# A change to a kernel

A Trainium2 kernel in Tile. Each change is traced through the code before it is run; then its result is given, and at the end why.

## The inputs

From the reference program:

~~~python
D_MODEL = 1024
BATCH = 1
SEQ = 512
DEPTH = 2
DEC_BATCH = 1
DEC_SEQ = 1024
PAST_LEN = 128
HEAD_DIM = 64
GRID_W = 64
A_HEADS = 8
A_KV_HEADS = 2
A_ROPE_THETA = 10000.0
A_Q_BLOCK = 128
B_HEADS = 8
B_PATTERNS = ((128, 1), (512, 4), (2048, 16))
B_ROPE_THETA = 500000.0
B_ROPE_DIMS = HEAD_DIM // 4
B_Q_BLOCK = 64
C_HEADS = 12
C_WIN_H = 8
C_WIN_W = 16
D_GROUPS = 4
D_GROUP_DIM = 64
A_WIDTH = A_HEADS * HEAD_DIM
A_KV_WIDTH = A_KV_HEADS * HEAD_DIM
B_WIDTH = B_HEADS * HEAD_DIM
C_WIDTH = C_HEADS * HEAD_DIM
D_WIDTH = D_GROUPS * D_GROUP_DIM
AB_SPLITS = (A_WIDTH, A_KV_WIDTH, A_KV_WIDTH, A_WIDTH, B_WIDTH, B_WIDTH, B_WIDTH, B_WIDTH)
AB_IN = sum(AB_SPLITS)
AB_OUT = A_WIDTH + B_WIDTH
CD_SPLITS = (C_WIDTH, C_WIDTH, C_WIDTH, C_WIDTH, D_WIDTH, D_WIDTH)
CD_IN = sum(CD_SPLITS)
CD_OUT = C_WIDTH + D_WIDTH
N_EVEN = (DEPTH + 1) // 2
N_ODD = DEPTH // 2
EPS = 1e-6
NEG_INF = -1e30
kernel_name = 'hybrid_bidir_encoder_two_groups'
_drawn_inputs = setup_inputs
def setup_inputs(seed: int = 0) -> dict:
    key = jax.random.key(seed)
    ks = jax.random.split(key, 16)
    f32 = jnp.float32
    d = D_MODEL
    return {
        'x_prompt': jax.random.normal(ks[0], (BATCH, SEQ, d), f32),
        'x_sample': jax.random.normal(ks[1], (DEC_BATCH, DEC_SEQ, d), f32),
        'c_prompt': jax.random.normal(ks[2], (BATCH, d), f32),
        'c_sample': jax.random.normal(ks[3], (DEC_BATCH, d), f32),
        'pre_g': 1.0 + 0.1 * jax.random.normal(ks[4], (DEPTH, d), f32),
        'post_g': 1.0 + 0.1 * jax.random.normal(ks[5], (DEPTH, d), f32),
        'ada_w': 0.3 * d ** -0.5 * jax.random.normal(ks[6], (DEPTH, d, 3 * d), f32),
        'ada_b': 0.01 * jax.random.normal(ks[7], (DEPTH, 3 * d), f32),
        'w_in_ab': d ** -0.5 * jax.random.normal(ks[8], (N_EVEN, d, AB_IN), f32),
        'w_out_ab': AB_OUT ** -0.5 * jax.random.normal(ks[9], (N_EVEN, AB_OUT, d), f32),
        'qn_a': 1.0 + 0.1 * jax.random.normal(ks[10], (N_EVEN, HEAD_DIM), f32),
        'kn_a': 1.0 + 0.1 * jax.random.normal(ks[11], (N_EVEN, HEAD_DIM), f32),
        'w_in_cd': d ** -0.5 * jax.random.normal(ks[12], (N_ODD, d, CD_IN), f32),
        'w_out_cd': CD_OUT ** -0.5 * jax.random.normal(ks[13], (N_ODD, CD_OUT, d), f32),
        'rpb_c': 0.1 * jax.random.normal(ks[14], (N_ODD, C_HEADS, 2 * C_WIN_H - 1, 2 * C_WIN_W - 1), f32),
        'lin_d': D_WIDTH ** -0.5 * jax.random.normal(ks[15], (N_ODD, D_WIDTH, D_WIDTH), f32),
    }
def setup_inputs(seed=0):
    import zlib
    import numpy as np
    out = dict(_drawn_inputs(seed))
    spreads = {}
    factors = {'ada_b': 3.288, 'qn_a': 8.0, 'kn_a': 8.0, 'rpb_c': 8.0}
    for name, (base, spread) in spreads.items():
        noise = np.random.default_rng([zlib.crc32(name.encode()), seed]).standard_normal(out[name].shape)
        drawn = base * np.exp(spread * noise) if base else spread * noise
        out[name] = __import__('jax').numpy.asarray(drawn.astype(out[name].dtype))
    for name, factor in factors.items():
        out[name] = (out[name] * factor).astype(out[name].dtype)
    return out
~~~

## The kernel

This version passes the check below. Parts that the changes do not touch are left out, as marked.

~~~python
from contextlib import ExitStack
import numpy as np
import concourse.bass as bass
import concourse.tile as tile
from concourse import mybir
from concourse._compat import with_exitstack
from concourse.masks import make_identity
F32 = mybir.dt.float32
F32R = mybir.dt.float32r
AF = mybir.ActivationFunctionType
ALU = mybir.AluOpType
AX = mybir.AxisListType
PSUM = bass.MemoryType.PSUM
DRAM = bass.MemoryType.DRAM
P = 128
D = 1024
KC = D // P
HD = 64
EPS = 1e-6
# ... lines 20 to 28 stand in the diff
class Group:
    def __init__(self, name, idx, S, u0):
        self.name, self.idx, self.S = name, idx, S
        self.NT = S // P
        self.U = S // 512
        self.u0 = u0
        self.n = S // 4
        self.hf = self.n // P
        self.rows = S // GRID
        self.nhalf = self.rows // 8
def groups():
    return [Group("s", 1, 1024, 0), Group("p", 0, 512, 2)]
def rope(pos, dim, theta):
    inv = (np.float32(theta) ** (-np.arange(0, dim, 2, dtype=np.float32) / np.float32(dim))).astype(np.float32)
    ang = pos.astype(np.float32)[:, None] * inv[None, :]
    return np.cos(ang).astype(np.float32), np.sin(ang).astype(np.float32)
def constants():
    c = {}
    for g in groups():
        S = g.S
        p = np.arange(S)
        t = 4 * (P * (p // 512) + p % P) + p % 512 // P
        cr, sr = rope(t // GRID, HD // 2, 10000.0)
        cc, sc = rope(t % GRID, HD // 2, 10000.0)
        cb, sb = rope(t, HD // 4, 500000.0)
        tab = np.concatenate([cr, cr, cc, cc, -sr, sr, -sc, sc, cb, cb, -sb, sb], 1)
        c["rope_" + g.name] = tab.reshape(g.NT, P, 160).transpose(1, 0, 2)
        H = S // 2
        k = np.arange(S)
        norm = 0.5 / np.sqrt(S * 64.0)
        cs = np.cos(2 * np.pi * ((np.arange(H)[:, None] * k[None, :]) % S) / S) * norm
        sn = -np.sin(2 * np.pi * ((np.arange(H)[:, None] * k[None, :]) % S) / S) * norm
        sn[0] = np.cos(np.pi * k) * norm
        b = np.arange(S).reshape(S // 512, 8, 4, 16).transpose(0, 2, 1, 3).reshape(-1)
        c["dft_" + g.name] = np.concatenate([cs, sn], 0)[:, b]
# ... lines 64 to 71 left out
    with np.errstate(divide="ignore"):
        cls = np.where(cnt > 0, np.log(np.maximum(cnt, 1e-9)), BIG)
    c["mask_b"] = np.concatenate([F0, J1, J0, J1, J0, L1, cls], 1)
    rr, jj = np.arange(P) // 16, np.arange(P) % 16
    mc = []
    for h in range(2):
        r0 = np.clip(8 * h + rr - 4, 0, 8)[:, None]
        kr = 4 * h + np.arange(12)[None, :]
        mc.append(np.where((kr >= r0) & (kr < r0 + 8), 0.0, BIG))
    for i in (0, 1, 3):
        c0 = np.clip(16 * i + jj - 8, 0, GRID - 16)[:, None]
        kc = 16 * i - 8 + np.arange(32)[None, :]
        mc.append(np.where((kc >= c0) & (kc < c0 + 16), 0.0, BIG))
    c["mask_c"] = np.concatenate(mc, 1)
    q = np.arange(64)
    ang = 2 * np.pi * ((q[:, None] * q[None, :]) % 64) / 64
    bd = np.zeros((2, P, P))
    for s in (0, 64):
        bd[0, s:s + 64, s:s + 64] = np.cos(ang)
        bd[1, s:s + 64, s:s + 64] = np.sin(ang)
    c["chan"] = bd.transpose(1, 0, 2)
    return {k: np.ascontiguousarray(v.astype(np.float32)) for k, v in c.items()}
class Body:
    def __init__(self, ctx, tc, aps, outs, dbg=None):
        self.ctx, self.tc, self.nc = ctx, tc, tc.nc
        self.a, self.o = aps, outs
        self.G = groups()
# ... lines 99 to 104 stand in the diff
    def mm(self, out, l, r, start, stop):
        self.nc.tensor.matmul(out, l, r, start=start, stop=stop, skip_group_check=True)
    def tr(self, out, in_):
        k = in_.shape[0]
        self.nc.tensor.transpose(out, in_, self.ident[:k, :k])
    def rsqrt(self, pool, ss, scale, w, name):
        nc = self.nc
        t = pool.tile([P, w], F32, tag="rs_t", name=name + "t", bufs=3)
        nc.vector.tensor_scalar(t, ss, scale, EPS, op0=ALU.mult, op1=ALU.add)
        r = pool.tile([P, w], F32, tag="rs_r", name=name + "r", bufs=4)
        nc.gpsimd.tensor_tensor(r, t, self.mhalf[:, :w], op=ALU.pow)
        return r
    def setup(self):
        nc, tc, ctx = self.nc, self.tc, self.ctx
        self.cp = cp = ctx.enter_context(tc.tile_pool(name="const", bufs=1))
        self.ps = ps = ctx.enter_context(tc.tile_pool(name="ps", bufs=2, space=PSUM))
        self.dr = dr = ctx.enter_context(tc.tile_pool(name="dr", bufs=1, space=DRAM))
        self.ident = cp.tile([P, P], F32, name="ident")
        make_identity(nc, self.ident)
        self.mhalf = cp.tile([P, 8], F32, name="mhalf")
        nc.vector.memset(self.mhalf, -0.5)
# ... lines 126 to 133 stand in the diff
        nc.vector.scalar_tensor_tensor(t2, th, 1.0, cT, op0=ALU.add, op1=ALU.mult)
        self.sc = cp.tile([P, KC, 32], F32, name="sc")
        nc.vector.memset(self.sc, 0.0)
        nc.vector.tensor_scalar_mul(self.sc[:, :, 0:2], t2.rearrange("p g j -> p j g"), 0.5)
        self.sel = cp.tile([P, 2], F32, name="sel")
        nc.vector.tensor_add(self.sel, self.ident[:, 0:2], self.ident[:, 32:34])
        nc.vector.tensor_add(self.sel, self.sel, self.ident[:, 64:66])
        nc.vector.tensor_add(self.sel, self.sel, self.ident[:, 96:98])
        self.adb = cp.tile([P, 2, 3, KC], F32, name="adb")
        self.x1 = {}
        for g in self.G:
            for h in range(g.hf):
                self.x1[g.name, h] = dr.tile([512, D], F32, name=f"x1_{g.name}{h}")
        self.modd = [dr.tile([2, D], F32, name=f"mod{l}") for l in range(2)]
        self.mod = cp.tile([P, 2, 2, KC, 2], F32, name="mod")
    def pD(self, name):
        return self.ps.tile([P, 512], F32, tag="D", name=name, bufs=DB)
# ... lines 151 to 156 left out
    def adaln(self, l, c, tag="x", slots=XB):
        nc, pool = self.nc, self.sb
        o = c * 512
        row, col = o // D, o % D
        aw = self.a["ada_w"][l].rearrange("(p j) e -> p j e", p=P)
        ps = self.pD(f"ada{l}{c}")
        for j in range(0, KC, 2):
            wt = pool.tile([P, 2, 512], F32, tag=tag, name=f"aw{l}{c}{j}", bufs=slots)
            self.dma(wt, aw[:, j:j + 2, o:o + 512])
            for k in range(2):
                q = 32 * ((j + k) % 4)
                self.nc.tensor.matmul(ps[q:q + 32, :], self.sc[:, j + k, :], wt[:, k], start=(j < 4), stop=(j >= 4),
                                      tile_position=(0, q), skip_group_check=True)
        parts = pool.tile([P, 2, 512], F32, tag="sp", name=f"mod{l}{c}", bufs=SPB)
        nc.scalar.copy(parts[:, 0], ps)
        if row == 2:
            mt = parts[0:2, 1]
            b = pool.tile([2, 2, 512], F32, tag="sp", name=f"mob{l}{c}", bufs=SPB)
            self.dma(b[:, 0], self.a["ada_b"][l:l + 1, o:o + 512].to_broadcast([2, 512]))
            self.dma(b[:, 1], self.a["post_g"][l:l + 1, col:col + 512].to_broadcast([2, 512]))
            po = self.pD(f"adg{l}{c}")[0:2]
            self.mm(po, self.sel, parts[:, 0], True, True)
            nc.vector.tensor_add(mt, po, b[:, 0])
            nc.vector.tensor_mul(mt, mt, b[:, 1])
            self.dma(self.modd[l][:, col:col + 512], mt)
            return
        pt = self.pD(f"adt{l}{c}")[:, 0:8].rearrange("p (k g) -> p k g", g=2)
        for k in range(4):
            self.mm(pt[:, k], parts[:, 0, k * P:(k + 1) * P], self.sel, True, True)
        ks = slice(4 * (c % 2), 4 * (c % 2) + 4)
        mod = self.mod[:, l, row, ks, :]
        nc.vector.tensor_add(mod, pt, self.adb[:, l, row, ks].unsqueeze(2).to_broadcast([P, 4, 2]))
        if row == 1:
            nc.vector.scalar_tensor_tensor(mod, mod, 1.0, self.adb[:, l, 2, ks].unsqueeze(2).to_broadcast([P, 4, 2]),
                                           op0=ALU.add, op1=ALU.mult)
    def gate_row(self, l, g, nm):
        t = self.sb.tile([P, D], F32, tag="row", name="row" + nm, bufs=RB)
        self.dma(t, self.modd[l][g.idx:g.idx + 1, :].to_broadcast([P, D]))
# ... lines 195 to 203 left out
    def operand(self, nm, c):
        return (self.sb.tile([P, 2, 512], F32R, tag="hh", name=f"hh{nm}{c}", bufs=HB),
                self.sb.tile([P, 2, 512], F32R, tag="hl", name=f"hl{nm}{c}", bufs=HB))
    def s1_norm(self, l, u, ys=None):
# ... lines 208 to 210 left out
        for j in range(4):
            i = 4 * gu + j
            nm = f"{l}{u}{j}"
            if ys:
                x = ys[j]
            else:
                x = pool.tile([P, D], F32, tag="x", name="x" + nm, bufs=XB)
# ... lines 218 to 224 left out
            r = self.rsqrt(pool, s1, 1.0 / D, 1, "r" + nm)
            nc.vector.tensor_scalar_mul(x, x, r)
            xs.append(x)
# ... lines 228 to 233 left out
    def s1_part(self, l, u, xs, H, n, pts={}, classes=False, alloc=None):
        nc = self.nc
        g, _ = self.unit_of[u]
        for c in range(len(H[0]), len(H[0]) + n):
            hh, hl = self.operand(f"{l}{u}", c)
            for e in range(2):
# ... lines 240 to 246 left out
                if e == 0:
                    nc.scalar.activation(tv, pt, AF.Identity, scale=scale, bias=shift)
                    nc.vector.tensor_copy(hh[:, e], t)
                    nc.vector.tensor_sub(hl[:, e], t, hh[:, e])
                else:
                    nc.vector.tensor_scalar(tv, pt, scale, shift, op0=ALU.mult, op1=ALU.add)
                    nc.scalar.copy(hh[:, e], t)
                    nc.gpsimd.tensor_sub(hl[:, e], t, hh[:, e])
            H[0].append(hh)
            H[1].append(hl)
    def s1(self, l, u):
        H = [], []
        self.s1_part(l, u, self.s1_norm(l, u), H, 4)
        return H
    def s1_steps(self, l, u, ys=None):
        H, xs = ([], []), self.s1_norm(l, u, ys)
        return H, lambda n: self.s1_part(l, u, xs, H, n, classes=ys is not None, alloc=(self.pT, self.pS))
    def w_pair(self, shape, name):
        self.wn += 1
        if self.wx and self.wn % (WB + WX) >= WB:
            pool, tag, bufs = self.wx, "wx", WX
        else:
            pool, tag, bufs = self.sb, "w", WB
        return [pool.tile(shape, F32R, tag=tag + x, name=f"w{x}{name}", bufs=bufs) for x in "hl"]
    def load_w(self, src, name, dve=()):
        nc, pool = self.nc, self.sb
        nc_ = src.shape[1]
        v = src.rearrange("(k p) c -> p k c", p=P)
        his, los = [], []
        for c in range(KC // 2):
            st = pool.tile([P, 2, nc_], F32, tag="ws", name=f"ws{name}{c}", bufs=WSB)
            self.dma(st, v[:, 2 * c:2 * c + 2, :])
            hi, lo = self.w_pair([P, 2, nc_], f"{name}{c}")
            nc.scalar.copy(hi, st)
            (nc.vector if c in dve else nc.gpsimd).tensor_sub(lo, st, hi)
            his.append(hi)
            los.append(lo)
        return his, los
# ... lines 285 to 291 stand in the diff
            rh, rl = his[k // 2][:, k % 2, :], los[k // 2][:, k % 2, :]
            self.mm(ps[:, t], lh, rh, n == 0, False)
            self.mm(ps[:, t], lh, rl, False, False)
            self.mm(ps[:, t], ll, rh, False, k == KC - 1)
    def chan_gemm(self, ps, H, w, c, blocks=False):
        hh, hl = H
        his, los = w
        o = ps.rearrange("p (i r j) -> p i r j", r=8, i=4) if blocks else ps
        for k in range(KC):
            lh, ll = (t[k // 2][:, k % 2, c * P:(c + 1) * P] for t in (his, los))
            rh, rl = (t[k // 2][:, k % 2, :] for t in (hh, hl))
            if blocks:
                rh, rl = (t.rearrange("p (r i j) -> p i r j", r=8, i=4) for t in (rh, rl))
            self.mm(o, lh, rh, k == 0, False)
            self.mm(o, lh, rl, False, False)
            self.mm(o, ll, rh, False, k == KC - 1)
    def spill_hl(self, ps, dst, u, scale, nm, classes=False):
        nc = self.nc
        st = self.sb.tile([P, 2, 512], F32R, tag="sp", name="sp" + nm, bufs=SPB)
# ... lines 311 to 322 left out
    def spill_v(self, ps, nh, dsts, nm):
        nc = self.nc
        st = self.sb.tile([P, 2, nh, P], F32R, tag="sp", name="vst" + nm, bufs=SPB)
# ... lines 326 to 332 left out
    def spill_v1(self, ps, nm):
        st = self.sb.tile([P, 2, 512], F32, tag="sp", name="vst" + nm, bufs=SPB)[:, :, 0:256]
        self.nc.scalar.mul(st, ps, 0.5)
        return st
    def spill_gate(self, ps, dst, nm):
        nc = self.nc
        st = self.sb.tile([P, 2, 512], F32, tag="sp", name="gt" + nm, bufs=SPB)
# ... lines 340 to 342 left out
    def qk_a(self, ps, nh, tab, dst, nm):
        nc, pool = self.nc, self.l0
# ... lines 345 to 362 left out
    def qk_b(self, ps, nh, tab, dst, nm):
        nc, pool = self.nc, self.l0
# ... lines 365 to 373 left out
    def scratch0(self):
        dr = self.dr
        self.qd, self.kd, self.vd, self.gd, self.md = {}, {}, {}, {}, {}
        for g in self.G:
            n = g.name
            for p in range(8):
                self.qd[0, n, p] = dr.tile([2, P, g.S], F32R, name=f"q0{n}{p}")
            for p in [0, 4, 5, 6, 7]:
                self.kd[0, n, p] = dr.tile([2, P, g.S], F32R, name=f"k0{n}{p}")
            self.vd[0, n, "a"] = dr.tile([g.S, 2, P], F32R, name=f"va0{n}")
            for q in range(2):
                self.vd[0, n, q] = dr.tile([g.S, 256], F32, name=f"vb0{n}{q}")
            for l in range(2):
                for u in range(g.U):
                    for k in range(KC):
# ... lines 389 to 399 stand in the diff
            self.rope_b(g)
        if kind == "kva":
            self.rope_a(g, 1)
        elif kind == "qa0":
            self.rope_a(g, 0)
        for u in us:
            self.s2_0_unit(Hs[u], u, w, typ, q, f"{kind}{u}")
    def s2_0_unit(self, H, u, w, typ, q, nm):
        pool = self.l0
        g, gu = self.unit_of[u]
        n = g.name
        if typ in ("ga", "gb"):
            for c in range(2):
                ps = self.pD(f"g{nm}{c}")
                self.chan_gemm(ps, H, w, c)
                self.flush()
                p = 2 * q + c + (4 if typ == "gb" else 0)
# ... lines 417 to 419 left out
        for jp in range(2):
            i = 4 * gu + 2 * jp
            ps = self.pD(f"t{nm}{jp}").rearrange("p (t c) -> p t c", t=2)
            self.tok_gemm(ps, H, w, jp)
            if jp == FLUSH:
                self.flush()
            if typ == "vb":
                dst = self.vd[0, n, q].rearrange("(r a) d -> r a d", r=4)[2 * jp:2 * jp + 2, P * gu:P * gu + P]
                self.dma(dst.rearrange("t p d -> p t d"), self.spill_v1(ps, f"{nm}{jp}"))
                continue
            js = slice(i, i + 2)
            t = pool.tile([P, 2, 256], F32, tag="qt", name=f"qt{nm}{jp}", bufs=QTB)
            toks.append(t)
            if typ == "kva":
                dst = self.vd[0, n, "a"][i * P:(i + 2) * P].rearrange("(t p) h d -> p t h d", t=2)
                self.spill_v(ps[:, :, 128:256], 2, [(dst, slice(0, 2))], f"{nm}{jp}")
                self.qk_a(ps[:, :, 0:128], 2, self.tab[:, js], t[:, :, 0:128], f"{nm}{jp}")
            elif typ == "qa":
                self.qk_a(ps, 4, self.tab[:, js], t, f"{nm}{jp}")
            else:
                self.qk_b(ps, 4, self.tabb[:, js], t, f"{nm}{jp}")
        if typ == "vb":
            return
        def finish():
            for c in range(1 if typ == "kva" else 2):
                pt = self.pD(f"qT{nm}{c}")
                for j in range(4):
                    o = pt[:, j * P:(j + 1) * P]
                    if typ == "qb":
                        o = pt.rearrange("p (t r a) -> p r t a", t=4, r=4)[:, j]
                    self.tr(o, toks[j // 2][:, j % 2, c * P:(c + 1) * P])
                if typ == "kva":
                    self.spill_hl(pt, self.kd[0, n, 0], gu, 1.0, nm)
                elif typ == "kb":
                    self.spill_hl(pt, self.kd[0, n, 4 + 2 * q + c], gu, 1.0, f"{nm}{c}", g.U > 1)
                else:
                    self.spill_hl(pt, self.qd[0, n, 2 * q + c + (4 if typ == "qb" else 0)], gu, 0.125, f"{nm}{c}")
        self.late.append(finish)
# ... lines 458 to 461 left out
    def rope_a(self, g, w):
        nc = self.nc
        t = self.l0.tile([P, g.NT, P], F32, name=f"rope{g.name}{w}", tag="rope", bufs=1)
# ... lines 465 to 473 left out
    def rope_b(self, g):
        self.tabb = self.l0.tile([P, g.NT, 32], F32, name=f"ropeb{g.name}", tag="ropeb", bufs=1)
        self.dma(self.tabb, self.a["rope_" + g.name][:, :, P:160])
    def load_q(self, src, row, u, name, twice=False):
        q = []
        for i, x in enumerate("hl"):
            t = self.sb.tile([P, 512], F32R, tag="q" + x, name=f"q{x}{name}", bufs=QB)
# ... lines 481 to 486 left out
            q.append(t)
        return q
    def load_k(self, src, row, S, name):
        k = self.sb.tile([P, S], F32R, tag="k", name="k" + name, bufs=KB)
        self.dma(k, src[:, row:row + HD, :])
        return k
# ... lines 493 to 495 left out
    def split_pt(self, pt, nm, w=512, rows=P):
        nc, pool = self.nc, self.sb
        h = pool.tile([P, 512], F32R, tag="pth", name="pth" + nm, bufs=PTB)
        nc.scalar.copy(h[:rows, :w], pt[:rows, :w])
        lo = pool.tile([P, 512], F32R, tag="ptl", name="ptl" + nm, bufs=PTB)
# ... lines 501 to 505 left out
    def copy_pt(self, pt, nm, w=512, rows=P):
        self.np += 1
        t = self.sb.tile([P, 512], F32, tag="pt" + "hl"[self.np % 2], name="ptc" + nm, bufs=PTB)
        (self.nc.vector.tensor_copy if self.np % PTD == 0 else self.nc.scalar.copy)(t[:rows, :w], pt[:rows, :w])
# ... lines 510 to 513 left out
    def fold(self, po, nm, w=512, view=None):
        nc = self.nc
        of = self.sb.tile([P, 512], F32, tag="ofin", name="of" + nm, bufs=FB)
# ... lines 517 to 522 left out
    def attn_a(self, g, kv):
# ... lines 524 to 526 left out
        km = self.load_k(self.kd[0, n, 0], HD * kv, S, f"a{n}{kv}")
        Vs = []
        for c in range(nh):
            V = pool.tile([P, 4, P], F32R, tag="V", name=f"Va{n}{kv}{c}", bufs=VB)
            self.dma(V, self.vd[0, n, "a"][512 * c:512 * c + 512, kv, :].rearrange("(t p) d -> p t d", p=P))
            Vs.append(V)
        for head in range(4 * kv, 4 * kv + 4):
            pr, hh = head // 2, head % 2
            for qp in range(NT // 2):
                if qp % 2 == 0:
                    q = self.load_q(self.qd[0, n, pr], HD * hh, qp // 2, f"a{n}{head}{qp}")
                nm = f"a{n}{head}{qp}"
                es = []
                for t in range(2):
# ... lines 541 to 543 left out
                    for c in range(nh):
                        ps = self.pS(f"s{nm}{t}{c}")
                        cs = slice(512 * c, 512 * c + 512)
                        self.qk(ps, q, slice(qi * P, (qi + 1) * P), km[:, cs])
                        nc.vector.tensor_reduce(mx[:, c:c + 1], ps, op=ALU.max, axis=AX.X, negate=True)
                        pss.append(ps)
# ... lines 550 to 553 left out
                    e = pool.tile([P, 1024], F32, tag="e", name=f"e{nm}{t}", bufs=EB)
# ... lines 555 to 565 left out
                    es.append(e)
# ... lines 567 to 579 left out
                self.dma(self.md[0, n, pr][HD * hh:HD * hh + HD, qp * 256:(qp + 1) * 256], of)
# ... lines 581 to 583 left out
    def load_vb(self, g, h, pr, nm):
        pool, n, nn = self.sb, g.name, g.n
        vsrc = self.vd[0, n, (pr - 4) // 2][:, P * (pr % 2):P * (pr % 2) + P]
        V1 = pool.tile([P, 5, P], F32, tag="V", name="V1" + nm, bufs=VB)
# ... lines 588 to 598 left out
        for c in range(g.U):
            V = pool.tile([P, 4, P], F32, tag="V", name=f"V2{nm}{c}", bufs=VB)
            self.dma(V, vsrc[512 * c:512 * c + 512].rearrange("(t p) d -> p t d", p=P))
            V2.append(V)
        return [V1], V2
    def attn_b_unit(self, g, h, head):
        nc, pool = self.nc, self.sb
        n, S, NT, nn, hf = g.name, g.S, g.NT, g.n, g.hf
        pr, hh = 4 + head // 2, head % 2
        nm = f"b{n}{head}{h}"
        km = self.load_k(self.kd[0, n, pr], HD * hh, S, nm)
        qh, ql = self.load_q(self.qd[0, n, pr], HD * hh, h, nm, True)
        qf = pool.tile([P, 512], F32, tag="qf", name="qf" + nm, bufs=1)
        nc.gpsimd.tensor_add(qf, qh, ql)
        kf, ql = km.bitcast(F32), ql[0:HD]
        if hh == 0:
            self.vt = self.load_vb(g, h, pr, nm)
        V1, V2 = [[t[:, i, HD * hh:HD * hh + HD] for t in ts for i in range(t.shape[1])] for ts in self.vt]
        k4 = km.rearrange("p (r a) -> p r a", r=4)
        es = [pool.tile([P, 1024], F32, tag="e", name=f"e{nm}{i}", bufs=EB) for i in range(2)]
        ev = []
        for t in range(4):
# ... lines 621 to 639 left out
            if nn == 256:
                m = self.mb[:, bo:bo + 256]
# ... lines 642 to 645 left out
            else:
                for x, (c0, c1, mo) in enumerate(((0, 256, bo), (256, 256 + nn, co))):
                    nc.vector.tensor_tensor_reduce(out=e[:, c0:c1], in0=ps[:, c0:c1], in1=self.mb[:, mo:mo + c1 - c0],
# ... lines 649 to 658 left out
            ev.append(e)
        po = self.pO(f"o{nm}")
        for gi in range(2):
            pt = self.pT(f"pt1{nm}{gi}")
            for i, (t, j) in enumerate(((0, 0), (0, 1), (1, 0), (1, 1))):
# ... lines 664 to 677 left out
        self.dma(self.md[0, n, pr][HD * hh:HD * hh + HD, 512 * h:512 * h + 512], of)
    def s3_operand(self, l, u):
        nc, pool = self.nc, self.sb
        g, gu = self.unit_of[u]
        n = g.name
        us = slice(gu * 512, gu * 512 + 512)
        ops = []
        for k in range(KC):
            if k % 2 == 0:
                ops.append(self.operand(f"m{l}{u}", k // 2))
            hh, hl = (t[:, k % 2] for t in ops[-1])
            st = pool.tile([P, 2, 512], F32, tag="sp", name=f"og{l}{u}{k}", bufs=SPB)
            self.dma(st[:, 0], self.md[l, n, k][:, us])
            self.dma(st[:, 1], self.gd[l, n, gu, k])
            t = st[:, 0]
            (nc.vector if k % 2 else nc.gpsimd).tensor_mul(t, t, st[:, 1])
            nc.scalar.copy(hh, t)
            nc.vector.tensor_sub(hl, t, hh)
        return [[o[i] for o in ops] for i in range(2)]
    def s3(self, l, u, tag="x", H=None, step=None, last=None):
        nc, pool = self.nc, self.sb
        g, gu = self.unit_of[u]
        n = g.name
        H = H or self.s3_operand(l, u)
        G = self.gate_row(l, g, f"g{l}{u}")
        ys = [pool.tile([P, D], F32, tag=tag, name=f"y{l}{u}{j}", bufs=XB if tag == "x" else EB) for j in range(4)]
        ss = [pool.tile([P, 4], F32, tag="yss", name=f"yss{l}{u}{j}", bufs=4) for j in range(4)]
        for job in range(4):
            c = slice(256 * job, 256 * job + 256)
            w = self.load_w(self.a["w_out_ab" if l == 0 else "w_out_cd"][0][:, c], f"o{l}{u}{job}", W3)
            for jp in range(2):
                ps = self.pD(f"y{l}{u}{job}{jp}").rearrange("p (t c) -> p t c", t=2)
                self.tok_gemm(ps, H, w, jp)
                for t in range(2):
                    j = 2 * jp + t
                    sq = pool.tile([P, 512], F32, tag="scr", name=f"ysq{l}{u}{job}{j}", bufs=SCB)
                    nc.scalar.activation(sq[:, 0:256], ps[:, t], AF.Square, accum_out=ss[j][:, job:job + 1])
                    nc.vector.tensor_mul(ys[j][:, c], ps[:, t], G[:, c])
            if step:
                step()
        r = last and last()
        for j in range(4):
            i = 4 * gu + j
            nm = f"{l}{u}{j}"
            xt, xb = ("sp", SPB) if (l, u) in XSP else ("x", XB)
            x = pool.tile([P, D], F32, tag=xt, name="xo" + nm, bufs=xb)
            if l == 0:
                self.dma(x, self.x_src(0, g, i))
            else:
                self.dma(x, self.blocks_of(self.x1[n, gu], g, j))
            s1 = pool.tile([P, 1], F32, tag="ys1", name="ys1" + nm, bufs=2)
            nc.vector.tensor_reduce(s1, ss[j], op=ALU.add, axis=AX.X)
            rs = self.rsqrt(pool, s1, 1.0 / D, 1, "yr" + nm)
            x, xr = ys[j], x
            nc.vector.scalar_tensor_tensor(x, x, rs, xr, op0=ALU.mult, op1=ALU.add)
            if l == 0:
                self.dma(self.x1[n, gu].rearrange("(a r) d -> r a d", r=4)[j], x)
            else:
                self.dma(self.blocks_of(self.o["y_sample" if g.idx else "y_prompt"][0], g, i), x)
        return ys, r
    def scratch1(self):
        dr = self.dr
        self.ut = {}
        for g in self.G:
            n = g.name
            for p in range(6):
                self.qd[1, n, p] = dr.tile([2, P, g.S], F32R, name=f"q1{n}{p}")
                self.kd[1, n, p] = dr.tile([2, P, g.S], F32R, name=f"k1{n}{p}")
            for q in range(3):
# ... lines 747 to 758 stand in the diff
        g, gu = self.unit_of[u]
        n = g.name
        if typ == "v":
            for jp in range(2):
                gr = 2 * gu + jp
                ps = self.pD(f"t{nm}{jp}").rearrange("p (t c) -> p t c", t=2)
                self.tok_gemm(ps, H, w, jp)
                st = self.spill_v1(ps, f"{nm}{jp}").rearrange("p t (h d) -> p t h d", h=2)
                for t in range(2):
                    self.dma(self.vd[1, n, q][:, 2 * t:2 * t + 2, :, gr, :].rearrange("h r c d -> (r c) h d"), st[:, t])
            return
        for c in range(2):
            ps = self.pD(f"c{nm}{c}")
            self.chan_gemm(ps, H, w, c, typ in "qgd")
            if typ == "q":
                self.spill_hl(ps, self.qd[1, n, 2 * q + c], gu, 1.0, f"{nm}{c}")
            elif typ == "k":
                self.spill_hl(ps, self.kd[1, n, 2 * q + c], gu, 1.0, f"{nm}{c}")
            elif typ in "gd":
                self.spill_gate(ps, self.gd[1, n, gu, 2 * q + c + (6 if typ == "d" else 0)], f"{nm}{c}")
            else:
                if gu == 0:
                    self.ut[n, c] = pool.tile([P, g.S], F32, name=f"u{n}{c}", tag="x", bufs=XB)
# ... lines 782 to 789 left out
                     t[:, :, 15 - j:15 - j + 32])
    def attn_c(self, g, h, quad):
        for head in range(4 * quad, 4 * quad + 4):
            self.attn_c_unit(g, h, head)
    def attn_c_unit(self, g, h, head):
        nc, pool = self.nc, self.sb
        n, S, nh = g.name, g.S, g.nhalf
        nrow = 12 if nh == 2 else 8
        NG = nrow // 4
        pr, hh = head // 2, head % 2
        nm = f"c{n}{head}{h}"
        T = self.l1.tile([P, nrow, 32], F32, tag="bt", name="T" + nm, bufs=2)
        r0 = 1 + 4 * h if nh == 2 else 5
        src = self.bias_dr[:, head, r0:r0 + nrow, :]
# ... lines 804 to 810 stand in the diff
            self.vt = []
            for i in range(4):
                c0, c1 = max(16 * i - 8, 0), min(16 * i + 24, GRID)
                V = pool.tile([P, NG, P], F32, tag="V", name=f"V{nm}{i}", bufs=VB)
                self.dma(V[0:4 * (c1 - c0)], vsrc[:, c0:c1, h:h + NG].rearrange("r c g d -> r c (g d)"))
                self.vt.append(V)
        Vs = [V[:, :, HD * hh:HD * hh + HD] for V in self.vt]
        if nh == 2:
            TT = self.l1.tile([P, nrow, 32], F32, tag="btr", name="TT" + nm, bufs=1)
            nc.gpsimd.tensor_add(TT, T, self.mrow[:, h, :].unsqueeze(2).to_broadcast([P, nrow, 32]))
            T = TT
        bias = {}
        for kind, wo, w in ((0, 8, 24), (1, 0, 32), (2, 0, 24)):
            b = self.l1.tile([P, nrow, w], F32, tag="bias", name=f"bi{nm}{kind}", bufs=BB)
            nc.gpsimd.tensor_add(b, T[:, :, wo:wo + w], self.mcol[:, kind, wo:wo + w].unsqueeze(1).to_broadcast([P, nrow, w]))
            bias[kind] = b
        po = self.pO("o" + nm)
        k3 = km.rearrange("p (r c) -> p r c", c=GRID)
        for i in range(4):
            c0, c1 = max(16 * i - 8, 0), min(16 * i + 24, GRID)
            w = c1 - c0
            W, kw = nrow * w, 4 * w
            b = bias[(0, 1, 1, 2)[i]]
            e = pool.tile([P, 1024], F32, tag="e", name=f"e{nm}{i}", bufs=EB)[:, 0:W]
            ps = self.pS(f"s{nm}{i}")[:, 0:W]
            self.qk(ps.rearrange("p (r c) -> p r c", c=w), q, slice(P * i, P * i + P), k3[:, :, c0:c1])
# ... lines 837 to 852 left out
        self.dma(self.md[1, n, pr][HD * hh:HD * hh + HD, 512 * h:512 * h + 512], self.fold(po, nm))
    def lin_fold(self, nm):
# ... lines 855 to 863 left out
        ln = pool.tile([P, 2, 512], F32, name="lin" + nm, tag="sp", bufs=SPB)
# ... lines 865 to 878 left out
    def fourier(self, g):
        nc, pool = self.nc, self.sb
        n, S = g.name, g.S
        H = S // 2
# ... lines 883 to 885 left out
        for c in range(2):
            u = self.ut[n, c]
            f = pool.tile([P, S], F32, name=f"f{n}{c}", tag="x", bufs=XB)
            rev = u[:, H + 1:S][:, ::-1]
            nc.vector.tensor_add(f[:, 1:H], u[:, 1:H], rev)
            nc.vector.tensor_sub(f[:, H + 1:S], u[:, 1:H], rev)
            nc.vector.tensor_copy(f[:, 0:1], u[:, 0:1])
            nc.vector.tensor_copy(f[:, H:H + 1], u[:, H:H + 1])
            fs.append(f)
        def second():
            ah, al = [], []
            for c in range(KT // 4):
                if g is self.gp:
                    th, tl = (x.rearrange("p a (b e) -> p (a b) e", e=256) for x in self.operand("f" + n, c))
                else:
                    th, tl = (pool.tile([P, 4, 256], F32R, tag="e", name=f"f{x}{n}{c}", bufs=EB) for x in "hl")
                ah += [th[:, t] for t in range(4)]
                al += [tl[:, t] for t in range(4)]
            for t in range(KT):
                cs = 0 if t < KT // 2 else 1
                ps = (self.pT if g is self.gs else self.pD)(f"a{n}{t}")[:, 0:256]
                s = slice(t * P, (t + 1) * P)
                uhl = pool.tile([P, 4, 2, P], F32R, tag="sp", name=f"uh{n}{t}", bufs=SPB)
# ... lines 909 to 921 left out
                if t == KT // 2:
                    pm = (self.pT if g is self.gs else self.pD)(f"am{n}")[0:2, 0:256]
# ... lines 924 to 927 left out
        def third(ah, al):
            for h in range(S // 512):
                hs = slice(512 * h, 512 * h + 512)
                po = [self.pD(f"od{n}{h}{e}") for e in range(2)]
                for t in range(KT):
                    st = pool.tile([P, 512], F32, tag="ws", name=f"ds{n}{h}{t}", bufs=WSB)
# ... lines 934 to 938 left out
                        es = slice(e * P, (e + 1) * P)
                        self.mm(po[e], ah[t][:, es], ch, t == 0, False)
                        self.mm(po[e], ah[t][:, es], cl, False, False)
                        self.mm(po[e], al[t][:, es], ch, False, t == KT - 1)
                for e in range(2):
                    m = pool.tile([P, 2, 512], F32, tag="sp", name=f"dm{n}{h}{e}", bufs=SPB)
                    nc.scalar.copy(m[:, 0], po[e])
                    self.dma(self.md[1, n, 6 + e][:, hs], m[:, 0])
        return second, third
    def run(self):
        self.setup()
        tc = self.tc
        self.sb = sb = self.ctx.enter_context(tc.tile_pool(name="sb", bufs=1))
# ... lines 952 to 974 stand in the diff
            for g, us in ((gp, [2]), (gs, [0, 1])):
                done = []
                if g is gs:
                    done = jobs[3:3 + LEAD0 + LEAD1]
                    for kind in done[:LEAD0]:
                        self.s2_0_job(Hs, [0], kind)
                    self.bias_shift()
                    self.s3(0, 2, "e")
                    Hs[1], step = self.s1_steps(0, 1)
                    for kind, i in zip(done[LEAD0:], ST0):
                        step(i[0])
                        self.s2_0_job(Hs, [0], kind)
                        step(i[1])
                for kind in jobs:
# ... lines 989 to 996 stand in the diff
                    elif kind == "vb0":
                        self.attn_b(g, 0, 0)
                    elif kind == "vb1":
                        self.attn_b(g, 0, 1)
                        if g is gs:
                            self.attn_b(g, 1, 0)
                            self.attn_b(g, 1, 1)
        with tc.tile_pool(name="l1", bufs=1) as self.l1:
            mk = self.l1.tile([P, 120], F32, name="mkc", tag="mkc", bufs=1)
            self.dma(mk, self.a["mask_c"])
            self.mrow = mk[:, 0:24].rearrange("p (h r) -> p h r", h=2)
            self.mcol = mk[:, 24:120].rearrange("p (k w) -> p k w", w=32)
            jobs = ["u0"] + [t + str(q) for q in range(3) for t in "kqv"] + ["g0", "g1", "g2", "d0"]
            Hs = {2: self.s1(1, 2)}
            for n, kind in enumerate(jobs):
                self.s2_1_job(Hs, [2], kind)
                if n == 0:
                    second, third = self.fourier(gp)
                if n == FP[0]:
# ... lines 1016 to 1029 stand in the diff
            Hs[1], step = self.s1_steps(1, 1, ys)
            for kind, i in zip(jobs[LEADA:lead], ST2):
                step(i[0])
# ... lines 1033 to 1039 stand in the diff
                    four = second()
                if n == FS[1]:
                    third(*four)
                    for q in range(3):
                        self.attn_c(gp, 0, q)
                elif kind[0] == "v":
                    self.attn_c(gs, 0, int(kind[1]))
# ... lines 1047 to 1053 stand in the diff
def trunk_kernel(ctx, tc, aps, outs, dbg=None):
    Body(ctx, tc, aps, outs, dbg).run()
def layout(inputs):
    f = {k: np.ascontiguousarray(np.asarray(v)) for k, v in inputs.items()}
    rpb = f.pop("rpb_c")[0]
# ... lines 1059 to 1064 stand in the diff
def kernel(**inputs):
    import concourse.bacc as bacc
    from concourse.bass_utils import run_bass_kernel_spmd
    arrays = layout(inputs)
    nc = bacc.Bacc("TRN2", target_bir_lowering=False, num_devices=1)
    aps = {k: nc.dram_tensor(k, v.shape, mybir.dt.from_np(v.dtype), kind="ExternalInput").ap()
           for k, v in arrays.items()}
    outs = {k: nc.dram_tensor(k, s, F32, kind="ExternalOutput").ap() for k, s in OUTS.items()}
    with tile.TileContext(nc, schedule_with_timeline_sim=True) as tc:
        trunk_kernel(tc, aps, outs)
    r = run_bass_kernel_spmd(nc, [arrays], core_ids=[0])
    return r.results[0]["y_prompt"], r.results[0]["y_sample"]
~~~

## The check

Each version is built for the chip and then run in the instruction-level simulator with its race detector on. The run must end, and the outputs must be finite and agree with the reference within bounds. A version can fail by a data race, a semaphore race, a deadlock, NaN or inf, wrong values, a read of memory that it has not written, or a refusal by the build. The simulator fills memory that was never written with NaN and refuses most reads of bytes that still belong to an earlier tile. Tile gives a tile its slot at its first write; tiles of one tag take their slots in the order in which the code first writes them, while other ready work may be reordered; a deadlock over slots is found when the kernel is built.

## Change 1, to the kernel above

~~~diff
--- before.py
+++ after.py
@@ -20,9 +20,13 @@
 BIG = -1.0e30
 GRID = 64
 NCH = 12
-XB, HB, WB, WSB, SPB, QB, KB, VB, EB, PTB, FB, BB, PTD = 5, 8, 4, 4, 3, 2, 1, 5, 4, 2, 2, 4, 3
+XB, HB, WB, WSB, SPB, QB, KB, VB, EB, PTB, FB, BB, PTD = 5, 8, 4, 4, 3, 2, 1, 5, 4, 2, 2, 4, 2
 DB, TB, OB, SB, QTB, FLUSH, QT2, RB, SCB, LEAD, LEAD0, LEAD1, N30, WX = 3, 2, 1, 2, 3, 1, 1, 1, 2, 2, 4, 3, 13, 2
 FP, FS = (0, 1), (0, 1)
+N30P = 13
+CK = 1
+PRE, KOUT = (("kva",), ()), 2
+MODW = []
 LEADA, XSP = 0, ((0, 0), (1, 0), (1, 1), (1, 2))
 ST0, ST1, ST2 = ((0, 0), (0, 2), (0, 2)), (0, 2, 2, 0, 0, 0, 0, 0, 0), ((0, 2), (0, 2))
 W0, W1, W3 = (), (1, 3), (1, 3)
@@ -99,6 +103,7 @@
         self.gs, self.gp = self.G
         self.unit_of = [(self.gs, 0), (self.gs, 1), (self.gp, 0)]
         self.wn, self.wx, self.rope_of, self.np = 0, None, None, 0
+        self.pre, self.outer = {}, KOUT
     def dma(self, dst, src):
         dst, src = (t.bitcast(F32) if t.dtype == F32R else t for t in (dst, src))
         self.nc.sync.dma_start(dst, src)
@@ -126,8 +131,7 @@
         self.scratch0()
         self.scratch1()
         cT = cp.tile([P, 2, KC], F32, name="cT")
-        for g, nm in ((0, "c_prompt"), (1, "c_sample")):
-            self.dma(cT[:, g, :], self.a[nm].rearrange("o (p j) -> p (o j)", p=P))
+        self.dma(cT, self.a["c"])
         th = cp.tile([P, 2, KC], F32, name="cth")
         nc.scalar.activation(th, cT, AF.Tanh, scale=0.5)
         t2 = cp.tile([P, 2, KC], F32, name="ct2")
@@ -285,7 +289,8 @@
     def tok_gemm(self, ps, H, w, jp):
         hh, hl = H
         his, los = w
-        steps = [(t, k) for t in range(2) for k in range(KC)] if jp == 0 else [(t, k) for k in range(KC) for t in range(2)]
+        outer, self.outer = jp == 1 or self.outer > 0, self.outer - 1
+        steps = [(t, k) for k in range(KC) for t in range(2)] if outer else [(t, k) for t in range(2) for k in range(KC)]
         for n, (t, k) in enumerate(steps):
             js = slice((2 * jp + t) * P, (2 * jp + t + 1) * P)
             lh, ll = (x[k // 2][:, k % 2, js] for x in (hh, hl))
@@ -389,11 +394,13 @@
                         self.gd[l, n, u, k] = dr.tile([P, 512], F32, name=f"g{l}{n}{u}{k}")
                 for k in range(KC):
                     self.md[l, n, k] = dr.tile([P, g.S], F32, name=f"m{l}{n}{k}")
+    def w_0(self, kind, u):
+        base = dict(qa=0, kv=512, ga=768, qb=1280, kb=1792, vb=2304, gb=2816)
+        c0 = base[kind[:2]] + (0 if kind == "kva" else 256 * int(kind[2]))
+        return self.load_w(self.a["w_in_ab"][0][:, c0:c0 + 256], f"{kind}{u}", W0)
     def s2_0_job(self, Hs, us, kind):
-        base = dict(qa=0, kva=512, ga=768, qb=1280, kb=1792, vb=2304, gb=2816)
         typ, q = (kind, 0) if kind == "kva" else (kind[:2], int(kind[2]))
-        c0 = base[typ] + 256 * q
-        w = self.load_w(self.a["w_in_ab"][0][:, c0:c0 + 256], f"{kind}{us[0]}", W0)
+        w = self.pre.pop(kind, None) or self.w_0(kind, us[0])
         g = self.unit_of[us[0]][0]
         if g is not self.rope_of:
             self.rope_of = g
@@ -747,12 +754,14 @@
                 self.vd[1, n, q] = dr.tile([2, 4, GRID, g.rows // 4, P], F32, name=f"v1{n}{q}")
         self.Gd = [[dr.tile([P, 2, 256], F32R, name=f"G{x}{cs}") for x in "hl"] for cs in range(2)]
         self.bias_dr = dr.tile([16, NCH, 24, 32], F32, name="bias_dr")
-    def s2_1_job(self, Hs, us, kind):
+    def s2_1_job(self, Hs, us, kind, mid=None):
         base = dict(q=0, k=768, v=1536, g=2304, u=3072, d=3328)
         typ, q = kind[0], int(kind[1])
         c0 = base[typ] + 256 * q
         w = self.load_w(self.a["w_in_cd"][0][:, c0:c0 + 256], f"1{kind}{us[0]}", W1)
-        for u in us:
+        for i, u in enumerate(us):
+            if i == 1 and mid:
+                mid()
             self.s2_1_unit(Hs[u], u, w, typ, q, f"1{kind}{u}")
     def s2_1_unit(self, H, u, w, typ, q, nm):
         nc, pool = self.nc, self.sb
@@ -804,7 +813,12 @@
         self.dma(T, bass.AP(src.tensor, src.offset, [[32, 8], [NCH * 24 * 32, 16], [1, 32 * nrow]]))
         T = T[:, ::-1, :]
         K0 = 4 * h * GRID
-        km = self.load_k(self.kd[1, n, pr][:, :, K0:K0 + nrow * GRID], HD * hh, nrow * GRID, nm)
+        ksrc = self.kd[1, n, pr][:, :, K0:K0 + nrow * GRID]
+        if hh and CK:
+            km = self.l1.tile([P, nrow * GRID], F32R, tag="kc", name="k" + nm, bufs=1)
+            self.dma(km, ksrc[:, HD:P])
+        else:
+            km = self.load_k(ksrc, HD * hh, nrow * GRID, nm)
         q = self.load_q(self.qd[1, n, pr], HD * hh, h, nm)
         if hh == 0:
             vsrc = self.vd[1, n, head // 4][pr % 2]
@@ -952,23 +966,22 @@
         gs, gp = self.gs, self.gp
         with tc.tile_pool(name="l0", bufs=1) as self.l0:
             H = [], []
-            for l in range(2):
-                self.dma(self.adb[:, l, 0:2].rearrange("p r k -> p (r k)"),
-                         self.a["ada_b"][l, 0:2 * D].rearrange("(m p) -> p m", p=P))
-                self.dma(self.adb[:, l, 2], self.a["pre_g"][l].rearrange("(k p) -> p k", p=P))
             self.adaln(0, 2, "hl", HB)
+            self.dma(self.adb, self.a["mod_b"])
             xs = self.s1_norm(0, 2)
             self.adaln(0, 0, "hl", HB)
+            for kind in PRE[0]:
+                self.pre[kind] = self.w_0(kind, 2)
             self.adaln(0, 3, "hh", HB)
+            for kind in PRE[1]:
+                self.pre[kind] = self.w_0(kind, 2)
             self.adaln(0, 1, "e", EB)
             pts = {k: self.s1_transpose(0, 2, xs, k, f) for k, f in enumerate([self.pS] * SB + [self.pT] * TB + [self.pO] * OB)}
             self.s1_part(0, 2, xs, H, 4, pts)
             self.qn = self.l0.tile([P, 2, HD], F32, name="qn", tag="qn", bufs=1)
             self.dma(self.qn[:, 0, :], self.a["qn_a"].to_broadcast([P, HD]))
             self.dma(self.qn[:, 1, :], self.a["kn_a"].to_broadcast([P, HD]))
-            self.mb = self.l0.tile([P, 1248], F32, name="mask_b", tag="mask", bufs=1)
-            self.dma(self.mb, self.a["mask_b"])
-            mods = [(0, 4), (0, 5)] + [(1, c) for c in range(6)]
+            mods = [(0, 4), (0, 5)] + MODW + [(1, c) for c in range(6)]
             self.late = []
             jobs = ["kva", "qa0", "qa1", "kb0", "qb0", "vb0", "kb1", "qb1", "vb1", "ga0", "ga1", "gb0", "gb1"]
             Hs = {2: H}
@@ -989,8 +1002,12 @@
                     if g is gp and kind == "ga0":
                         Hs[0] = self.s1(0, 0)
                     self.s2_0_job(Hs, [1] if kind in done else us, kind)
-                    if mods:
-                        self.adaln(*mods.pop(0))
+                    m = mods.pop(0) if mods else None
+                    if m:
+                        self.adaln(*m)
+                    if g is gp and kind == "qa1":
+                        self.mb = self.l0.tile([P, 1248], F32, name="mask_b", tag="mask", bufs=1)
+                        self.dma(self.mb, self.a["mask_b"])
                     if kind == "kb0":
                         self.attn_a(g, 0)
                         self.attn_a(g, 1)
@@ -1016,14 +1033,16 @@
                     four = second()
                 if n == FP[1]:
                     third(*four)
+                if n == N30P:
+                    H0 = self.s3_operand(0, 0)
                 if n == N30:
-                    ys, H = self.s3(0, 0, last=(lambda: self.s3_operand(0, 1)) if n == len(jobs) - 1 else None)
+                    ys, H = self.s3(0, 0, H=H0, last=(lambda: self.s3_operand(0, 1)) if n == len(jobs) - 1 else None)
                     Hs[0], step = self.s1_steps(1, 0, ys)
                     st = iter(ST1)
                 elif n > N30:
                     step(next(st))
             self.wx = self.l1
-            lead = LEAD
+            lead, ops = LEAD, []
             for kind in jobs[:LEADA]:
                 self.s2_1_job(Hs, [0], kind)
             ys, _ = self.s3(0, 1, "e", H, lambda: step(next(st)))
@@ -1033,7 +1052,8 @@
                 self.s2_1_job(Hs, [0], kind)
                 step(i[1])
             for n, kind in enumerate(jobs):
-                self.s2_1_job(Hs, [1] if kind in jobs[:lead] else [0, 1], kind)
+                mid = (lambda: ops.append(self.s3_operand(1, 2))) if n == len(jobs) - 1 else None
+                self.s2_1_job(Hs, [1] if kind in jobs[:lead] else [0, 1], kind, mid)
                 if n == 0:
                     second, third = self.fourier(gs)
                 if n == FS[0]:
@@ -1047,7 +1067,7 @@
                     if kind == "v2":
                         for q in range(3):
                             self.attn_c(gs, 1, q)
-            H = self.s3_operand(1, 2)
+            H = ops[0]
             for u in (2, 0, 1):
                 _, H = self.s3(1, u, H=H, last=(lambda: self.s3_operand(1, (u + 1) % 3)) if u != 1 else None)
 @with_exitstack
@@ -1059,6 +1079,9 @@
     pad = np.zeros((NCH, 24, 48), rpb.dtype)
     pad[:, 4:19, 8:39] = rpb
     f["rpb_pad"] = np.ascontiguousarray(pad[:, ::-1])
+    f["c"] = np.ascontiguousarray(np.stack([f.pop("c_prompt")[0], f.pop("c_sample")[0]]).reshape(2, P, KC).transpose(1, 0, 2))
+    b = np.concatenate([f["ada_b"][:, :2 * D].reshape(2, 2, KC, P), f.pop("pre_g").reshape(2, 1, KC, P)], 1)
+    f["mod_b"] = np.ascontiguousarray(b.transpose(3, 0, 1, 2))
     f.update(constants())
     return f
 OUTS = {"y_prompt": (1, 512, D), "y_sample": (1, 1024, D)}
~~~

### Trace

1. Hunks in order.
- Constants: `PTD` 3→2; new `N30P = 13`, `CK = 1`, `PRE`, `KOUT = 2`, `MODW = []`.
- `__init__`: `self.pre`, `self.outer`.
- `setup`: `cT` is filled by one DMA from `a["c"]`.
- `tok_gemm`: the loop order depends on a counter `self.outer`.
- `w_0` / `s2_0_job`: weight load split off, `self.pre.pop`; tags `ws`, `wh`, `wl`.
- `s2_1_job`: a `mid` callback between units.
- `attn_c_unit`: odd heads use new tag `kc` in pool `l1`.
- `run`, l0: the four `adb` DMAs become one, placed after `self.adaln(0, 2, "hl", HB)`; the `kva` weights are preloaded; the `mask_b` load moves after `qa1`.
- `run`, l1: `H0` at `N30P`; `s3_operand(1, 2)` moves into `mid` (tags `hh`, `hl`, `sp`).
- `layout`: packs `c` and `mod_b`, pops `pre_g`, `c_prompt`, `c_sample`.

2. `PTD`. `copy_pt` increments `self.np`, takes tag `"pt" + "hl"[self.np % 2]`, and uses VectorE when `self.np % PTD == 0`. With 2, the `pth` tiles are copied by VectorE and the `ptl` tiles by ScalarE. Both engines read PSUM and write SBUF legally with either divisor. Closed.

3. `c`. `np.stack(...)` is [2, 1024]; `reshape(2, P, KC)` makes index p·8+j, as `"o (p j) -> p (o j)"` did; the transpose gives [128, 2, 8], the shape of `cT`. Row 0 is the prompt and row 1 the sample, matching `idx`. Closed.

4. `mod_b` layout. `f["ada_b"][:, :2 * D].reshape(2, 2, KC, P)` joined with `pre_g` as (2, 1, 8, 128) is (2, 3, 8, 128). `transpose(3, 0, 1, 2)` gives (128, 2, 3, 8), the shape of `self.adb`. Slots 0 and 1 hold shift and scale bias, slot 2 holds `pre_g`, and element (p, l, r, k) is feature k·128+p. The content equals what the four removed DMAs delivered. `ada_b` itself stays for the `row == 2` branch. The content is right; the time of delivery is the next question.

5. When is `adb` first read? The order in `run` is now `self.adaln(0, 2, "hl", HB)`, then `self.dma(self.adb, self.a["mod_b"])`. Run the call with l = 0, c = 2: `o = c * 512` = 1024; `row, col = o // D, o % D` = 1, 0.
- j = 0, 2, 4, 6: the weight tiles load and the matmuls write `ps`.
- `parts[:, 0]` is copied from `ps`.
- `if row == 2:` is false, so there is no early return.
- `pt` is filled by four matmuls; `ks` = slice(0, 4).
- `nc.vector.tensor_add(mod, pt, self.adb[:, l, row, ks]...)` reads `adb[:, 0, 1, 0:4]`.
- `if row == 1:` is true: `scalar_tensor_tensor` reads `adb[:, 0, 2, 0:4]`.

6. Who wrote those bytes? `setup` only creates the tile: `self.adb = cp.tile([P, 2, 3, KC], F32, name="adb")`, with no memset, unlike `self.sc` and `self.mhalf`. The removed loop over `l` was its only printed writer before `adaln(0, 2)`. Its replacement is issued after the call returns. Nothing in `adaln` defers the two VectorE instructions; they are traced inside the call.

Could the scheduler hoist the DMA above the read? The dependence tracked between the earlier-traced read and the later-traced write of one tile is write-after-read, so the DMA is held behind both VectorE instructions. Reordering therefore cannot rescue it; the read precedes the write on every schedule. Could an omitted line write `adb`? The omitted lines 151 to 156 stand among the PSUM helper methods, and `setup` is printed around the tile's creation; the diff shows the loads in `run` being replaced. No printed line closes the suspicion. This is a read of a tile that was never written, met at the start of the kernel. The consequence, if the read were let through, is NaN in `mod[:, 0, 1, 0:4, :]`, spreading through `s1_part`; the read itself comes first.

7. Preloaded weights. `w_0("kva", 2)` gives `base["kv"]` = 512, offset 0, and four `ws`, `wh`, `wl` tiles, filling `WB = 4` and `WSB = 4`. The later `adaln` calls use `hh` and `e`, so nothing waits on `w` slots until `qa0`, after the `kva` matmuls have read them. `self.pre.pop(kind, None)` hits once for u = 2; the `gs` pass loads again. `qa1` gives 0 + 256. Closed.

8. `tok_gemm`. The tuple assignment evaluates `self.outer > 0` with the old value, so the first two calls (jp 0 and 1 of `kva`) use the k-outer order. In that order n = 0 (t = 0) has start; t = 1, k = 0 has no start. The Trainium skill says in the PSUM page that `first_mm` clears the bits of the whole 2 KiB bank in the quadrants written, so t = 1's columns are overwritten by their first matmul and then accumulate. Either order is right.

9. `mask_b`. It is now loaded after `qa1` for `gp`; the printed readers are in `attn_b_unit`, which first runs after `vb0`, index 5 against index 2. The write comes first in program order.

10. `kc`. `ksrc[:, HD:P]` is [2, 64, nrow·64], 128 rows into [P, nrow·GRID], the same form as `load_k` with row 64. For `gs` that is 768 floats, 3072 B per partition in one slot. The total of `l1` cannot be formed from the printed lines. Each odd head's tile waits on the previous odd head's matmuls, which do not depend on it. No cycle appears.

11. `H0` and `mid`. `jobs` for l1 has 1 + 9 + 3 + 1 = 14 entries, so `N30P` = 13 = `N30` is the last trip, and `H0` is formed just before `s3(0, 0, H=H0)`, as before. `mid` runs at `i == 1` of the last job, whose list is [0, 1] while that job is outside `jobs[:lead]`, lead = 2. By then unit 0's last matmuls on `Hs[0]` are traced, so four of the eight `hh`/`hl` slots can be released for `s3_operand(1, 2)`. Its `md[1, "p"]` inputs come from `third` at `FP[1]` and from `attn_c(gp, ...)` at `FS[1]`, earlier trips. `ops[0]` exists afterwards.

12. Weighing. The moved `adb` load is the only fault found, certain on every schedule and reached in the first `adaln` call. Steps 7 to 11 show nothing earlier. The forecast is a refusal of an unwritten read at `self.adb[:, l, row, ks]`; a NaN report is the nearest alternative naming of the same fault.

Verdict before the run: it reads memory that it has not written, or goes out of bounds (chance of passing: 3 in 100).

### Result

The version read memory that it had not written, or went out of bounds.

~~~text
RuntimeError: Attempt to read data for sbuf tensor adb_230 (id: 13) accessed memory that's uninitialized
~~~

## Trying a fix

Steps 5 and 6 found this fault: the message's adb_230 is the tile self.adb, which adaln(0, 2, "hl", HB) reads before self.dma(self.adb, self.a["mod_b"]) writes it. The packed load has only to come before that first call; its single DMA can stay.

~~~diff
--- before.py
+++ after.py
@@ -967,6 +967,6 @@
         with tc.tile_pool(name="l0", bufs=1) as self.l0:
             H = [], []
+            self.dma(self.adb, self.a["mod_b"])
             self.adaln(0, 2, "hl", HB)
-            self.dma(self.adb, self.a["mod_b"])
             xs = self.s1_norm(0, 2)
             self.adaln(0, 0, "hl", HB)
~~~

With the load written first, both VectorE reads of adb in adaln(0, 2) wait for the whole [128, 2, 3, 8] tile, and every later call finds it filled. The swap adds no tile and no space. What remains is a second fault hidden so far, later in the run than the read of adb. Chance of passing: 85 in 100.

The patched version passed the check.

The pass confirms that the order of the load and the first `adaln` call was the fault; the patched version was not run on a chip. The patch cures it and keeps the single packed DMA. What it gives up is the place behind the first call: the `mod_b` load now stands in the code ahead of that call's weight loads. The other parts of the change passed together; none was tested alone.

## Why change 1 failed

The deciding rule, that a VectorE read of SBUF never written is refused, comes from the check's description and the message. Before the change the loop over `l` filled `adb` ahead of the first `adaln`, and that order alone protected the reads, since `setup` only creates the tile.

A chip would be harmed too (not run): by the code's order, VectorE would take whatever bytes lay in `adb` as bias and `pre_g` for half the scale row of layer 0, and `mod` would most likely be wrong.

The trace in hindsight. The forecast was right and for the right cause. Steps 5 and 6 decided it: the traced indices of `adaln(0, 2)` and the search for an earlier writer. Recounted: 2·512 = 1024, row 1, col 0, `ks` 0 to 4; l1 `jobs` 1 + 9 + 3 + 1 = 14, last index 13; `vb0` index 5, `qa1` index 2; 768 floats, 3072 B. Step 6 leaned on left-out lines 151 to 156 not writing `adb`; the message settles that. The patched version keeps the preload, `KOUT`, `kc`, `mid` and `mask_b` changes, so the conclusions of steps 7 to 11 that no fault lies there are borne out, in the simulator only.

To carry over. When a change merges or moves the loads that fill a tile, follow each call that now stands before the load, with its branch conditions evaluated, and check whether it already reads bytes that only the load writes.
